# A change to a kernel

A Trainium2 kernel in raw Bass. Each change is traced through the code before it is run; then its result is given, and at the end why.

## The inputs

From the reference program:

~~~python
D_MODEL = 1024
BATCH = 1
SEQ = 512
DEPTH = 1
CHUNK = 64
EPS = 1e-6
NEG_INF = -1e30
CONV_CH = 512
CONV_K = 31
N_Q_HEADS = 8
N_KV_HEADS = 2
HEAD_DIM = 64
Q_GROUP = N_Q_HEADS // N_KV_HEADS
ATTN_WIDTH = N_Q_HEADS * HEAD_DIM
KV_WIDTH = N_KV_HEADS * HEAD_DIM
WINDOW = 128
WINDOW_CHUNKS = WINDOW // CHUNK
BAND = WINDOW_CHUNKS * CHUNK
N_BRANCH = 2
OFF_CONV = 0
OFF_Q = OFF_CONV + 2 * CONV_CH
OFF_K = OFF_Q + ATTN_WIDTH
OFF_V = OFF_K + KV_WIDTH
OFF_GATE = OFF_V + KV_WIDTH
IN_COLS = OFF_GATE + N_BRANCH * D_MODEL
PEER_HEADS = 8
PEER_NKEYS = 128
PEER_N = PEER_NKEYS * PEER_NKEYS
PEER_QDIM = 256
PEER_HALF = PEER_QDIM // 2
PEER_TOPK = 16
PEER_BLOCK = 128
N_MOD = 6
kernel_name = "hybrid_conv_swa_peer_block"
_drawn_inputs = setup_inputs
def setup_inputs(seed: int = 0) -> dict:
    key = jax.random.key(seed)
    ks = jax.random.split(key, 24)
    f32 = jnp.float32
    nrm = lambda k, shape, sc: jax.random.normal(k, shape, f32) * sc
    return {
        "x": nrm(ks[0], (BATCH, SEQ, D_MODEL), 1.0),
        "c": nrm(ks[1], (BATCH, D_MODEL), 1.0),
        "w_ada": nrm(ks[2], (DEPTH, D_MODEL, N_MOD * D_MODEL), D_MODEL ** -0.5),
        "b_ada": nrm(ks[3], (DEPTH, N_MOD * D_MODEL), 0.02),
        "g_norm1": 1.0 + nrm(ks[4], (DEPTH, D_MODEL), 0.02),
        "w_in": nrm(ks[5], (DEPTH, D_MODEL, IN_COLS), D_MODEL ** -0.5),
        "w_dw": nrm(ks[6], (DEPTH, CONV_K, CONV_CH), CONV_K ** -0.5),
        "b_dw": nrm(ks[7], (DEPTH, CONV_CH), 0.02),
        "ln_g": 1.0 + nrm(ks[8], (DEPTH, CONV_CH), 0.02),
        "ln_b": nrm(ks[9], (DEPTH, CONV_CH), 0.02),
        "w_conv_out": nrm(ks[10], (DEPTH, CONV_CH, D_MODEL), CONV_CH ** -0.5),
        "w_attn_out": nrm(ks[11], (DEPTH, ATTN_WIDTH, D_MODEL), ATTN_WIDTH ** -0.5),
        "attn_sinks": nrm(ks[12], (DEPTH, N_Q_HEADS), 0.5),
        "w_out": nrm(ks[13], (DEPTH, D_MODEL, D_MODEL), D_MODEL ** -0.5),
        "g_norm2": 1.0 + nrm(ks[14], (DEPTH, D_MODEL), 0.02),
        "w_pq": nrm(ks[15], (DEPTH, D_MODEL, PEER_HEADS * PEER_QDIM), D_MODEL ** -0.5),
        "sub_keys": nrm(ks[16], (DEPTH, PEER_HEADS, 2, PEER_NKEYS, PEER_HALF), PEER_HALF ** -0.5),
        "peer_u": nrm(ks[17], (DEPTH, PEER_N, D_MODEL), D_MODEL ** -0.5),
        "peer_v": nrm(ks[18], (DEPTH, PEER_N, D_MODEL), PEER_TOPK ** -0.5),
        "g_final": 1.0 + nrm(ks[19], (D_MODEL,), 0.02),
    }
def setup_inputs(seed=0):
    import zlib
    import numpy as np
    out = dict(_drawn_inputs(seed))
    spreads = {}
    factors = {'b_ada': 2.745,
     'g_norm1': 5.462,
     'b_dw': 6.081,
     'ln_g': 27.589,
     'ln_b': 27.118,
     'attn_sinks': 8.0,
     'g_norm2': 16.569,
     'g_final': 7.839}
    for name, (base, spread) in spreads.items():
        noise = np.random.default_rng([zlib.crc32(name.encode()), seed]).standard_normal(out[name].shape)
        drawn = base * np.exp(spread * noise) if base else spread * noise
        out[name] = jnp.asarray(drawn.astype(out[name].dtype))
    for name, factor in factors.items():
        out[name] = (out[name] * factor).astype(out[name].dtype)
    return out
~~~

## The kernel

This version passes the check below. Parts that the changes do not touch are left out, as marked.

~~~python
import math
import numpy as np
import concourse.bass as bass
from concourse import mybir
from contextlib import ExitStack
P = 128
D = 1024
T = 512
KT = D // P
TB = T // P
CT = 4
TAPS = 31
HEADS = 8
# ... lines 14 to 16 left out
PH = 8
NK = 128
# ... lines 19 to 21 left out
DOTS = 8
# ... lines 23 to 25 left out
DT = DB * P
XT = NK
HT = 32
PIECES = DT // HT
PRING = 2
EVERY = 4
EARLY = XT // EVERY
GAP = 11
GROUPS = DT // 4
BODY = 16
LATE = BODY - BODY // EVERY
TURNS = XT // BODY
# ... lines 38 to 49 left out
N_PROJ = N_LN + 2
N_WOUT = N_PROJ + KT
N_RMS2 = N_WOUT + KT
# ... lines 53 to 55 left out
def build(nc, stream, wada, skT, xT, cols, rows, biasd, identd, puT, pu, pv, gmat, hsave, out):
    f32, f32r, i32, u32 = mybir.dt.float32, mybir.dt.float32r, mybir.dt.int32, mybir.dt.uint32
    ALU, ACT, AX = mybir.AluOpType, mybir.ActivationFunctionType, mybir.AxisListType
    NEG = -3.0e38
    with ExitStack() as ctx:
        def sb(name, shape, dt=f32):
            return ctx.enter_context(nc.sbuf_tensor(name, shape, dt))
        def sem(name):
            return ctx.enter_context(nc.semaphore(name))
# ... lines 65 to 77 left out
        hT = big[:, 8 * D:12 * D].rearrange("p (k t) -> p k t", k=KT)
# ... lines 79 to 87 left out
        ones = sb("ones", [P, P])
# ... lines 89 to 93 left out
        std, rstd = stats[:, 0:T], stats[:, T:2 * T]
# ... lines 95 to 105 left out
        sq = att[:, 6 * T:8 * T].rearrange("p (a t) -> p a t", a=2)
# ... lines 107 to 151 left out
        def ada_count(i):
            return 16 * SLOT[:i + 1].count(SLOT[i])
# ... lines 154 to 161 left out
        w_dw = colv[:, 76:76 + CT * TAPS].rearrange("p (m k) -> p m k", m=CT)
        ccol = colv[:, 200:208]
        gfin = rowv[:, HEADS:HEADS + D]
        Q = mid[:, :]
        qh = Q[:, 0:4 * T].rearrange("p (e s t) -> p e s t", e=2, s=2)
        sc = Q[:, 4 * T:4 * T + 2 * 8 * NK].rearrange("p (e r n) -> p e r n", e=2, r=8)
        o1 = 4 * T + 2 * 8 * NK
        sc2 = Q[:, o1:o1 + 8 * NK].rearrange("p (r n) -> p r n", r=8)
# ... lines 170 to 172 left out
        A4 = attnT[:, :, :].rearrange("p m (b h k) -> p m b h k", h=PH, k=TOPK)
        bests, gw, isel, jsel = (A4[:, q] for q in range(4))
        eight = lambda o: att[:, o:o + TB * 2 * TOPK]
        vals, vidx = (eight(o).rearrange("p (b s k) -> p b s k", b=TB, s=2) for o in (0, 128))
# ... lines 177 to 180 left out
        vidx, pos, seg, low4, sh, mask, c15 = (a.bitcast(u32) for a in (vidx, pos, seg, low4, sh, mask, c15))
        diag = sq[:, :, :].rearrange("p a (q c) -> p (a q) c", c=P)
# ... lines 183 to 186 left out
        piece = big[:, 2 * D:10 * D].rearrange("p (a i t) -> p a i t", a=PRING, i=NK)
# ... lines 188 to 195 left out
        graw = att[:, 0:8 * DT].rearrange("p (s h a t) -> p s h a t", s=2, h=PIECES, a=4)
# ... lines 197 to 217 left out
        rden_ready = sem("rden_ready")
        consts = sem("consts")
        cond_ready = sem("cond_ready")
        tile_done = sem("tile_done")
        bank_free = [sem(f"bank_free{b}") for b in range(BANKS)]
# ... lines 223 to 228 stand in the diff
        gates_ready = sem("gates_ready")
        s_done, s_biased = sem("s_done"), sem("s_biased")
        nmx_ready, exp_done, p_ready = sem("nmx_ready"), sem("exp_done"), sem("p_ready")
        pt_done, pt_ready = sem("pt_done"), sem("pt_ready")
        o_done, o_ready = sem("o_done"), sem("o_ready")
        dve_step = sem("dve_step")
        dve_turn = sem("dve_turn")
# ... lines 236 to 240 left out
        sc_done, sc_ready, sc_free = sem("sc_done"), sem("sc_ready"), sem("sc_free")
# ... lines 242 to 247 left out
        piece_out = [sem(f"piece_out{k}") for k in range(PRING)]
# ... lines 249 to 262 left out
        def rest_after(n):
            return (n - GAP) * GROUPS // (EARLY + 1 - GAP) + 1
        def freed(eng, n):
            eng.wait_ge(bank_free[n % BANKS], n // BANKS + 1)
        block = ctx.enter_context(nc.Block())
        @block.sync
        def _(sp):
            sp.dma_start(colv[:, :], cols).then_inc(small_here, 16)
            def load_pair(p):
                if p >= P_WOUT:
                    sp.wait_ge(pair_begun, p + 2)
                elif p >= 4:
                    sp.wait_ge(pair_begun, p - 2)
                sp.dma_start(wring[:, p % 4, :, :, :].rearrange("p a b c -> p (a b c)"), stream[p, :, :]
                             ).then_inc(w_here[p % 4], 16)
            def load_ada(i):
                c = ada_before(i)
                if c in DIRECT:
                    sp.wait_ge(ada_eaten, DIRECT.index(c) + 1)
                elif c >= 0:
                    sp.wait_ge(ada_used, taken(c))
                sp.dma_start(ada_slot(i), wada[i, :, :]).then_inc(ada_here[SLOT[i]], 16)
            sp.dma_start(hT, xT).then_inc(x_here, 16)
            for i in range(2 * KT):
                load_ada(i)
                if i == 0:
                    sp.dma_start(ident[:, :], identd).then_inc(ident_here, 16)
# ... lines 290 to 300 left out
            sp.dma_start(rowv[:, :], rows).then_inc(late_here, 16)
            sp.wait_ge(ada_used, taken(3 * KT - 1))
            sp.dma_start(bias, biasd).then_inc(late_here, 16)
            for p in range(4, P_WOUT):
                load_pair(p)
            sp.wait_ge(s_done, TB * PAIRS)
# ... lines 307 to 318 left out
            sp.wait_ge(ada_used, taken(CHUNKS - 1))
            sp.dma_start(skw, skT).then_inc(skw_here, 16)
            for p in range(P_PQ, STREAM):
                load_pair(p)
            def load_u(n, e):
                sp.dma_start(uraw[:, e, :], puT[bass.ds(n, 1), :, :].rearrange("a p f -> (a p) f")
                             ).then_inc(u_here[e], 16)
            sp.wait_ge(pair_begun, STREAM - 2 + 4 + 1)
            for n in range(2):
                load_u(n, n)
            for n in range(2, GAP + 2):
                sp.wait_ge(ulo_gap, n - 1)
                load_u(n, n % 2)
            for p in range(GROUPS):
                for n in range(GAP, EARLY):
                    if rest_after(n) == p:
                        sp.wait_ge(ulo_early, n - GAP + 1)
                        load_u(n + 2, n % 2)
                if p % 8 == 7:
                    k = p // 8
                    sp.wait_ge(g_taken, p + 1 + 4)
                    sp.dma_start(gmat[k:k + 1, :, :].rearrange("a p f -> (a p) f"),
                                 piece[:, k % PRING, :, :].rearrange("p i t -> p (i t)")
                                 ).then_inc(piece_out[k % PRING], 16)
                if p == GROUPS - 5:
                    sp.wait_ge(piece_out[0], 16 * (PIECES // PRING))
                    sp.wait_ge(piece_out[1], 16 * (PIECES // PRING - 1))
                    for e in range(2):
                        sp.dma_start(vraw[:, e, :, :], pv[2 * e * P:(2 * e + 2) * P, :].rearrange("(a p) f -> p a f", p=P)
                                     ).then_inc(v_here[e], 16)
                    sp.dma_start(graw[:, 1, 0:PIECES - 1, :, :].rearrange("p h a t -> p h (a t)"),
                                 gmat[0:PIECES - 1, :, 0:4 * HT].rearrange("h p f -> p h f")).then_inc(g_here[1], 16)
            def load_v(g, e):
                sp.wait_ge(vlo_ready, g * BODY + 2 * e + 2)
                sp.dma_start(vraw[:, e % 2, :, :],
                             pv[bass.ds((g * BODY + 2 * e) * P, 2 * P), :].rearrange("(a p) f -> p a f", p=P)
                             ).then_inc(v_here[e % 2], 16)
            def load_g(g, q):
                sp.wait_ge(a_ready, g * BODY + 4 * q + 4)
                sp.dma_start(graw[:, (q + 1) % 2, :, :, :].rearrange("p h a t -> p h (a t)"),
                             gmat[:, :, bass.ds((g * BODY + 4 * q) * HT, 4 * HT)].rearrange("h p f -> p h f")
                             ).then_inc(g_here[(q + 1) % 2], 16)
# ... lines 361 to 366 stand in the diff
                        load_v(g, e)
                    for _ in range(1 if e % 2 else 2):
                        if not (last and i >= LATE - 2):
# ... lines 370 to 377 stand in the diff
                load_turn(g)
            for e in range(2):
                sp.wait_ge(h_saved[e], 16 * (TB + 1))
            sp.wait_ge(alo_ready, EVERY * (-(-4 * D // DT)) + 3)
            sp.dma_start(h_tok, hsave.rearrange("p (b d) -> p b d", b=TB)).then_inc(h_here, 16)
            load_turn(TURNS - 1, True)
            for b in range(TB):
                sp.wait_ge(y_out, b + 1)
                sp.dma_start(out[b * P:(b + 1) * P, :], yout[:, b, :]).then_inc(out_done, 16)
            sp.wait_ge(out_done, 16 * TB)
        @block.gpsimd
        def _(pool):
            nc.gpsimd.memset(ones[:, :], 1.0).then_inc(consts, 1)
# ... lines 391 to 393 left out
            nc.gpsimd.iota(iotan[:, :], pattern=[[1, NK]], base=0, channel_multiplier=0,
# ... lines 395 to 399 left out
            nc.gpsimd.sem_inc(sel_free, 1)
            STEPS = 9
            def select_half(h, e, half, done):
                n = [half * 5]
                def pstep(ins):
# ... lines 405 to 407 left out
                    nc.gpsimd.sem_inc(pool_turn, 1)
# ... lines 409 to 412 left out
                for w in (8, 4, 2):
                    pstep(nc.gpsimd.tensor_tensor(x[:, :, :, 0:w], x[:, :, :, 0:w], x[:, :, :, w:2 * w],
                                                  ALU.add))
                i = nc.gpsimd.tensor_tensor(dst[:, :, bass.ds(h, 1), :].rearrange("p b a k -> p b (a k)"),
                                            x[:, :, :, 0], x[:, :, :, 1], ALU.add)
# ... lines 418 to 425 left out
            def rest_gap(n):
                pool.wait_ge(uhi_ready, n + 1)
                nc.gpsimd.sem_inc(pool_turn, 1)
                nc.gpsimd.tensor_tensor(Us[:, n % 2, 1, :], uraw[:, n % 2, :], Us[:, n % 2, 0, :].bitcast(f32),
                                        ALU.subtract).then_inc(ulo_gap, 1)
            with pool.Fori(0, PH // 2 - 2) as h2:
                for e in range(2):
                    select(h2 * 2 + e, e, h2 * (2 * STEPS) + e * STEPS)
            select(PH - 4, 0, (PH - 4) * STEPS)
            rest_gap(0)
            rest_gap(1)
            pool.wait_ge(pos_ready, PH - 2)
            select_half(PH - 3, 1, 0, (PH - 3) * STEPS)
            rest_gap(2)
            select_half(PH - 3, 1, 1, (PH - 3) * STEPS)
            for n in range(3, 5):
                rest_gap(n)
            pool.wait_ge(pos_ready, PH - 1)
            select_half(PH - 2, 0, 0, (PH - 2) * STEPS)
            rest_gap(5)
            select_half(PH - 2, 0, 1, (PH - 2) * STEPS)
            for n in range(6, GAP):
                rest_gap(n)
            def fetch(table, it, r0, first=False):
                for half in range(2):
                    if not first or half:
                        pool.wait_ge(row_used, it * (2 * DOTS) + (r0 + half * DOTS - ROWBUF + 1))
                    nc.gpsimd.tensor_copy(islot[:, half, :], eidx[:, bass.ds(it * (2 * DOTS) + half * DOTS, DOTS)]
                                          ).then_inc(slot_copied, 1)
                    pool.wait_ge(slot_copied, it * 2 + (r0 // DOTS + half + 1))
                    nc.gpsimd.sem_inc(pool_turn, 1)
                    for s in range(DOTS):
                        r = half * DOTS + s
                        if s and not (first and r < ROWBUF):
                            pool.wait_ge(row_used, it * (2 * DOTS) + (r0 + r - ROWBUF + 1))
                            nc.gpsimd.sem_inc(pool_turn, 1)
# ... lines 462 to 466 left out
            for k in range(PRING):
                pool.wait_ge(piece_out[k], 16 * (PIECES // PRING))
# ... lines 469 to 475 left out
        def _(pe):
            def bank(n):
                if n >= BANKS:
                    pe.wait_ge(bank_free[n % BANKS], n // BANKS)
                return ps[:, n % BANKS, :]
            def column_sum(o, sq0, k, count):
                pe.wait_ge(sq_ready, sq0 + k + 1)
                mm = nc.tensor.matmul(o, ones[:, :], sq[:, (sq0 + k) % 2, :], start=(k == 0), stop=(k == count - 1))
                mm.then_inc(sq_used if k < count - 1 else tile_done, 1)
            def column_sums(n, sq0, count):
                o = bank(n)
                for k in range(count):
                    column_sum(o, sq0, k, count)
# ... lines 489 to 533 left out
            for k in range(KT):
                pe.wait_ge(n1lo_ready, k + 1)
                for j in range(2):
                    mm = three(pair[j], j, k, begins=(j == 0 and k == 0))
                    if k == KT - 1:
                        mm.then_inc(tile_done, 1)
            for j in range(2, 2 * P_GATE):
                mm = front_tile(bank(N_CONV + j), j)
                mm.then_inc(tile_done, 1)
# ... lines 543 to 601 left out
            def attn_projection(d):
# ... lines 603 to 610 left out
                mm = product(ps[:, 4 + d % 4, :], lambda k: wring[:, p % 4, d % 2, CT + k, :], lambda k: attnT[:, k, :], CT,
# ... lines 612 to 614 left out
            o = bank(N_LN)
            pe.wait_ge(y_ready, CT)
            mm = product(o, lambda k: ones[:, :], lambda k: y[:, k, :], CT)
            mm.then_inc(tile_done, 1)
            attn_projection(1)
            attn_projection(2)
            column_sums(N_LN + 1, KT, CT)
            for d in range(3, KT):
                attn_projection(d)
            for d in range(KT):
                p = P_PROJ + d // 2
                if d == 0:
                    pe.wait_ge(silu_ready, CT)
                mm = product(bank(N_PROJ + d), lambda k: wring[:, p % 4, d % 2, k, :], lambda k: y[:, k, :], CT,
                             begins=(d % 2 == 0))
                mm.then_inc(tile_done, 1)
            for d in range(KT):
                pe.wait_ge(wout_lo, d + 1)
                o = bank(N_WOUT + d)
                for k in range(KT):
                    if d == 0:
                        pe.wait_ge(merged_lo, k + 1)
                    hi, lo = (wparts[:, d % 2, w, k * P:(k + 1) * P] for w in range(2))
                    for a, b in ((hi, 0), (hi, 1), (lo, 0)):
                        mm = nc.tensor.matmul(o, a, mparts[:, b, k, :], start=(k == 0 and a is hi and b == 0),
                                              stop=(k == KT - 1 and a is lo))
# ... lines 641 to 649 stand in the diff
                for q in range(4):
                    mm = nc.tensor.transpose(ps[:, 6 + i % 2, q * P:(q + 1) * P],
                                             src[:, 4 * half + q, b * P:(b + 1) * P], ident[:, :])
                mm.then_inc(side_done, 1)
            for r in range(2):
                for s in range(4):
                    p = P_PQ + 4 * r + s
                    pe.wait_ge(w_here[p % 4], w_count(p))
                    for j in range(2):
# ... lines 659 to 662 left out
                        mm.then_inc(tile_done, 1)
                        if r == s == j == 0:
                            modulation(5).then_inc(mod_done, 1)
                    if r == s == 0:
                        pe.wait_ge(mod_ready, 5)
                        for half in range(2):
                            for q in range(4):
                                mm = nc.tensor.matmul(ps[:, 6 + half, q * P:(q + 1) * P], ones[:, :],
# ... lines 671 to 674 left out
                    pe.wait_ge(sc_ready, r * 4 + s + 1)
# ... lines 676 to 686 left out
                    transposed(2 + w, hT, w // 2, w % 2)
            for half in range(2):
                transposed(2 + 2 * TB + half, nT, 0, half)
            def hidden(n, e, early=False):
                if not early:
                    pe.wait_ge(ulo_ready, n - (EARLY - 1))
                elif n < GAP:
                    pe.wait_ge(ulo_gap, n + 1)
                else:
                    pe.wait_ge(ulo_early, n - GAP + 1)
                pe.wait_ge(gel_ready, n + 1)
                for k in range(KT):
                    hi, lo = (Us[:, e, w, k * P:(k + 1) * P] for w in range(2))
                    for a, b in ((hi, 0), (hi, 1), (lo, 0)):
                        mm = nc.tensor.matmul(ps[:, 6 + e, 0:DT], a, xs[:, b, k, :],
                                              start=(k == 0 and a is hi and b == 0), stop=(k == KT - 1 and a is lo))
# ... lines 703 to 705 left out
            for n in range(GAP - 1):
                hidden(n, n % 2, True)
            pe.wait_ge(list_in, 1)
            for q, src in enumerate((isel, jsel, gw)):
                o = bank(N_LIST + q)
# ... lines 711 to 713 left out
                mm.then_inc(tile_done, 1)
            hidden(GAP - 1, (GAP - 1) % 2, True)
            for q in range(3):
                freed(pe, N_LIST + q)
            nc.tensor.sem_inc(oh_used, 12)
# ... lines 719 to 740 left out
            def dense_turn(g, last=False, first=False):
                for d in range(BODY):
                    nxt = d + 1
                    if nxt % EVERY != EVERY - 1 and not (last and nxt == BODY):
                        i = nxt - nxt // EVERY
                        hidden(g * LATE + (EARLY + i), i % 2)
                    output(g * BODY + d, d % 2, last and d == BODY - 1, first and d == 0)
# ... lines 748 to 754 left out
        def _(act):
# ... lines 756 to 758 left out
            def squares(src, n0, used, count, need):
                for k in range(count):
                    need(k)
                    if k >= 2:
                        act.wait_ge(sq_used, used + k - 1)
                    f(sq[:, (n0 + k) % 2, :], src(k), ACT.Square).then_inc(sq_ready, 1)
            def root(n, count):
                act.wait_ge(tile_done, n + 1)
# ... lines 767 to 777 left out
            def w_round(j):
                p = j // 2
                act.wait_ge(w_here[p % 4], w_count(p))
                if HIS <= j < 2 * P_GATE + HIS:
                    act.wait_ge(tile_done, N_CONV + j - HIS + 1)
# ... lines 783 to 796 left out
            for j in range(2 * P_GATE):
                n = N_CONV + j
                act.wait_ge(tile_done, n + 1)
                if j < 2 * CT:
                    if j % 2:
                        m = j // 2
                        if m >= 2:
                            freed(act, n - 5)
                        f(sg[:, m % 2, :], ps[:, n % BANKS, :], ACT.Sigmoid).then_inc(bank_free[n % BANKS], 1)
                else:
                    c = j - 2 * CT
# ... lines 808 to 810 left out
                    if c == 0:
                        act.wait_ge(bank_free[n % BANKS], n // BANKS + 1)
                        nc.scalar.sem_inc(vt_ready, 1)
# ... lines 814 to 861 left out
            squares(lambda k: y[:, k, :], KT, KT - 1, CT, lambda k: act.wait_ge(yc_ready, k + 1))
            root(N_LN + 1, CT * P)
            for m in range(CT):
# ... lines 865 to 868 left out
            def wout_round(d):
                p = P_WOUT + d // 2
                act.wait_ge(w_here[p % 4], w_count(p))
                if d >= 2:
                    act.wait_ge(tile_done, N_WOUT + d - 1)
                f(wparts[:, d % 2, 0, :], wring[:, p % 4, d % 2, :, :].rearrange("p k c -> p (k c)"), ACT.Copy
                  ).then_inc(wout_hi, 1)
            for k in range(KT):
                if k == 4:
                    wout_round(0)
                    wout_round(1)
                act.wait_ge(merged, k + 1)
# ... lines 881 to 887 stand in the diff
            for k in range(KT):
                act.wait_ge(n_ready, k + 1)
                f(xs[:, 0, k, :], nT[:, k, P:T], ACT.Copy).then_inc(xhi_ready, 1)
            for half in range(2):
                act.wait_ge(side_done, half + 1)
                f(g2row[:, half * T:(half + 1) * T], ps[:, 6 + half, :], ACT.Copy).then_inc(side_free, 1)
            nc.scalar.sem_inc(sc_ready, 1)
            nc.scalar.sem_inc(sc_free, 2)
            for e in range(2):
                nc.scalar.sem_inc(h_saved[e], 16)
# ... lines 898 to 901 left out
            def two_heads(h2, last=False):
                h = h2 * 2
                for e in range(2):
                    if last:
                        round_u(e, e, 0)
                    for half in range(2):
                        n0 = N_PQ + 2 * e + half
                        act.wait_ge(tile_done, h * 2 + n0 + 1)
# ... lines 910 to 912 left out
                    for c in range(2):
                        i = f(sc[:, e, 4 * c:4 * c + 4, :].rearrange("p r n -> p (r n)"), ps[:, 4 + c, :], ACT.Copy)
                    i.then_inc(sc_ready, 1)
# ... lines 916 to 920 left out
            with act.Fori(0, PH // 2 - 1) as h2:
                two_heads(h2)
            act.wait_ge(xlo_ready, KT)
            nc.scalar.sem_inc(u_done, 2)
            nc.scalar.sem_inc(gel_ready, 2)
            two_heads(PH // 2 - 1, True)
            for half in range(2):
                act.wait_ge(side_done, 3 + 2 * TB + half)
                act.wait_ge(h_saved[half], 16 * (TB + 1))
                f(n_tok[:, half * T:(half + 1) * T], ps[:, 6 + half, :], ACT.Copy).then_inc(side_free, 1)
            def gelu_early(n):
# ... lines 932 to 938 stand in the diff
                    for q in (0, 2):
                        i = N_LIST + q
                        act.wait_ge(tile_done, i + 1)
                        f(lists[:, q, :], ps[:, i % BANKS, 0:DT], ACT.Copy).then_inc(bank_free[i % BANKS], 1)
                gelu_early(n)
                round_u(n + 2, n % 2, (n + 2) // 2)
            nc.scalar.sem_inc(g_taken, 4)
            for i in range(GROUPS):
                c, k = i % 4, i // 8
                if i % 8 == 0 and k >= PRING:
                    act.wait_ge(piece_out[k % PRING], 16 * (k // PRING))
                act.wait_ge(oh_used, i + 1 + 12)
                f(piece[:, k % PRING, :, i % 8 * 4:i % 8 * 4 + 4].rearrange("p i t -> p t i"),
                  ps[:, c, :].rearrange("p (t i) -> p t i", t=4), ACT.Copy).then_inc(g_taken, 1)
                for n in range(GAP, EARLY):
                    if rest_after(n) == i:
                        gelu_early(n)
                        if n >= GAP + 1:
                            round_u(n + 1, (n + 1) % 2, (n + 1) // 2)
            act.wait_ge(g_taken, GROUPS + 4)
            f(graw[:, 1, PIECES - 1, :, :], piece[:, (PIECES - 1) % PRING, 0:4, :], ACT.Copy).then_inc(g_last, 1)
            nc.scalar.sem_inc(ulo_ready, 1)
            nc.scalar.sem_inc(alo_ready, 3)
            nc.scalar.sem_inc(v_done, 2)
            nc.scalar.sem_inc(vlo_ready, 4)
            nc.scalar.sem_inc(a_ready, 8)
            def deviation(b):
                act.wait_ge(y_sum, b + 1)
                f(acc[:, 1, :], yout[:, b, :], ACT.Square, accum_out=ssum[:, b:b + 1]).then_inc(y_sq, 1)
                act.wait_ge(y_sq, b + 1)
                f(sstd[:, b:b + 1], ssum[:, b:b + 1], ACT.Sqrt, bias=eps[:, 0:1], scale=1.0 / D).then_inc(y_std, 1)
            def dense_turn(g, last=False):
                for d in range(BODY):
                    o = g * BODY + d
                    nxt = d + 1
                    if nxt % EVERY != EVERY - 1 and not (last and nxt == BODY):
                        i = nxt - nxt // EVERY
                        round_u(g * LATE + (EARLY + i), i % 2, g * (LATE // 2) + (EARLY + i) // 2)
                    if d % EVERY != EVERY - 1:
                        i = d - d // EVERY
                        act.wait_ge(u_done, g * LATE + (EARLY + i + 1 + 2))
                        before = 3 if d % EVERY < 2 else 2
                        act.wait_ge(alo_ready, o + (1 + 3 - before))
                        f(gel[:, i % 2, :], ps[:, 6 + i % 2, 0:DT], ACT.Gelu).then_inc(gel_ready, 1)
                    act.wait_ge(v_here[d // 2 % 2], g * (BODY * 4) + (d // 4 + 1) * 16)
                    act.wait_ge(v_done, o + 1)
                    f(Vs[:, d % 2, 0, :], vraw[:, d // 2 % 2, d % 2, :], ACT.Copy).then_inc(vhi_ready, 1)
                    if last and d == BODY - 2:
                        deviation(0)
            with act.Fori(0, TURNS // 2) as g:
                dense_turn(g)
            act.wait_ge(dots_ready, SLOTS // DOTS)
            f(act_w[:, :], dots[:, :], ACT.Gelu).then_inc(gelu_ready, 1)
            with act.Fori(TURNS // 2, TURNS - 1) as g:
                dense_turn(g)
            dense_turn(TURNS - 1, True)
# ... lines 995 to 997 left out
        def _(dve):
            v = nc.vector
            count = [0]
            def step(ins):
                count[0] += 1
                ins.then_inc(dve_step, 1)
            def settled():
                dve.wait_ge(dve_step, count[0])
            def scale_rows(stage, between=None):
                n = N_RMS2 if stage else N_RMS1
                freed(dve, n)
                step(v.reciprocal(rstd, std))
                settled()
                for k in range(KT):
                    if stage and k == 0:
                        dve.wait_ge(gate_done, 2 * KT)
                    v.tensor_tensor(nT[:, k, :], hT[:, k, :], rstd, ALU.mult).then_inc(scaled, 1)
# ... lines 1015 to 1018 left out
            def chunk(i):
# ... lines 1020 to 1028 left out
                else:
                    op.then_inc(macc_ready, 1)
                    dve.wait_ge(macc_ready, q + 1)
                    v.sem_inc(ada_used, 1)
# ... lines 1033 to 1035 left out
            def n1_rest(k, at):
                dve.wait_ge(dve_step, at)
# ... lines 1038 to 1043 left out
            def glu(m):
                n = N_CONV + 2 * m
                dve.wait_ge(tile_done, n + 1)
# ... lines 1047 to 1050 left out
            def taps(count):
                for _ in range(count):
# ... lines 1053 to 1062 left out
                    else:
                        dve.wait_ge(dve_step, tap_end[m])
# ... lines 1065 to 1076 left out
            def first_coefficients():
# ... lines 1078 to 1080 left out
                v.scalar_tensor_tensor(coef[:, 0, :], mod[:, KT:2 * KT], 1.0, g1, ALU.add, ALU.mult).then_inc(mod_ready, 1)
# ... lines 1082 to 1113 left out
            for a in range(TB * PAIRS):
# ... lines 1115 to 1123 left out
                v.tensor_tensor(ssb[:, a % 2, :, c0:KEYS], S[:, :, c0:KEYS], bias[:, 2 * m:2 * m + 2, c0:KEYS],
                                ALU.add).then_inc(s_biased, 1)
                dve.wait_ge(s_biased, a + 1)
                step(v.tensor_reduce(mx[:, a % 2, :], ssb[:, a % 2, :, c0:KEYS], axis=AX.X, op=ALU.max))
# ... lines 1128 to 1133 left out
                step(v.tensor_tensor(den[:, a % 2, :], rs[:, a % 2, :], es[:, a % 2, :], ALU.add))
# ... lines 1135 to 1138 left out
            taps(CT * TAPS)
# ... lines 1140 to 1146 left out
            dve.wait_ge(y_ready, CT)
            dve.wait_ge(tile_done, N_LN + 1)
            v.tensor_scalar(rstd, ps[:, N_LN % BANKS, :], 1.0 / (CT * P), None, ALU.mult
                            ).then_inc(bank_free[N_LN % BANKS], 1)
            freed(dve, N_LN)
            for m in range(CT):
# ... lines 1153 to 1156 left out
            freed(dve, N_LN + 1)
            step(v.reciprocal(rstd, std))
            settled()
            dve.wait_ge(yc_ready, CT)
            for m in range(CT):
# ... lines 1162 to 1175 left out
            for d in range(KT):
# ... lines 1177 to 1179 left out
                dve.wait_ge(tile_done, n + 1)
# ... lines 1181 to 1183 left out
                freed(dve, n)
                v.tensor_tensor(gates[:, d, :], gates[:, d, :], gates[:, KT + d, :], ALU.add).then_inc(merged, 1)
                if d >= 1:
                    merged_rest(d - 1)
                if d == 5:
                    wout_rest(0)
                    wout_rest(1)
# ... lines 1191 to 1207 stand in the diff
                if k == 2:
                    dve.wait_ge(mod_done, 3)
                    take_mod(MOD3, 3 * KT, 5 * KT).then_inc(mod_ready, 1)
                    dve.wait_ge(mod_ready, 3)
                    v.scalar_tensor_tensor(coef[:, 1, :], mod[:, 4 * KT:5 * KT], 1.0, g2, ALU.add, ALU.mult
# ... lines 1213 to 1215 left out
            step(take_mod(MOD3, 5 * KT, 6 * KT))
            settled()
            for k in range(KT):
                i = v.tensor_scalar(diag[:, k, :], ident[:, :], mod[:, 5 * KT + k:5 * KT + k + 1], None, ALU.mult)
            i.then_inc(mod_ready, 1)
            step(v.memset(c15, 15))
            base = count[0]
            per = [0]
# ... lines 1224 to 1231 stand in the diff
                dve.wait_ge(sel_free, h + 1)
                for half in range(2):
                    i = v.tensor_tensor(hot[:, half].rearrange("p b k a -> p (b k) a"),
                                        posa[:, half].rearrange("p b k -> p (b k)").unsqueeze(2)
                                        .broadcast_to([P, TB * TOPK, TOPK]),
# ... lines 1237 to 1269 stand in the diff
                        hstep(v.tensor_tensor(
# ... lines 1271 to 1310 stand in the diff
            dve.wait_ge(pos_ready, PH)
            for half in range(2):
                step(v.tensor_tensor(hot[:, half], hot[:, half], vidf[1][:, :, half, :].unsqueeze(2)
                                     .broadcast_to([P, TB, TOPK, TOPK]), ALU.mult))
            settled()
            for half, dst in enumerate((isel, jsel)):
                step(v.tensor_reduce(dst[:, :, PH - 1, :], hot[:, half], axis=AX.X, op=ALU.add))
            dve.wait_ge(sm_exp, 1)
            gv = gw.rearrange("p b h k -> p (b h) k")
            step(v.tensor_reduce(gsum[:, :], gv, axis=AX.X, op=ALU.add))
            settled()
            step(v.reciprocal(gsum[:, :], gsum[:, :]))
            settled()
            dve.wait_ge(sel_free, PH)
            v.tensor_tensor(gv, gv, gsum[:, :].unsqueeze(2).broadcast_to([P, TB * PH, TOPK]), ALU.mult
                            ).then_inc(list_in, 1)
            v.scalar_tensor_tensor(eidx[:, :], isel[:, 0, :, :].rearrange("p h k -> p (h k)"), float(NK),
                                   jsel[:, 0, :, :].rearrange("p h k -> p (h k)"), ALU.mult, ALU.add
                                   ).then_inc(idx_ready, 1)
            dve.wait_ge(tile_done, N_LIST + 2)
            v.tensor_copy(lists[:, 1, :], ps[:, (N_LIST + 1) % BANKS, 0:DT]).then_inc(bank_free[(N_LIST + 1) % BANKS], 1)
            for q in range(3):
                freed(dve, N_LIST + q)
# ... lines 1334 to 1337 left out
            for i in range(GROUPS):
# ... lines 1339 to 1347 left out
                for n in range(GAP, EARLY):
# ... lines 1349 to 1356 left out
            def weigh(g, d):
                o, a = g * BODY + d, d % 2
                if d % EVERY == EVERY - 1:
                    act_t = early[:, bass.ds(g * (BODY // EVERY) + d // EVERY, 1), :].rearrange("p a t -> p (a t)")
# ... lines 1361 to 1365 left out
                ga = act_t.rearrange("p (h t) -> p h t", h=PIECES)
# ... lines 1367 to 1369 left out
                v.sem_inc(dve_turn, 1)
# ... lines 1371 to 1377 left out
            def dot(g, s):
                dve.wait_ge(row_here[s % ROWBUF], g * (16 * DOTS // ROWBUF) + (s // ROWBUF + 1) * 16)
                v.tensor_tensor_reduce(out=row[:, s % ROWBUF, :], in0=row[:, s % ROWBUF, :], in1=n_tok, scale=1.0, scalar=0.0,
                                       op0=ALU.mult, op1=ALU.add, accum_out=dot1[:, s:s + 1]).then_inc(row_used, 1)
            def dots_out(g):
                dve.wait_ge(row_used, g * DOTS + DOTS)
                v.tensor_copy(dots[:, bass.ds(g * DOTS, DOTS)], dot1[:, :]).then_inc(dots_ready, 1)
                dve.wait_ge(dots_ready, g + 1)
            def add_row(g, s):
                half = TURNS // 2
# ... lines 1388 to 1390 left out
                v.scalar_tensor_tensor(acc[:, s % 2, :], row[:, s % ROWBUF, :],
                                       act_w[:, bass.ds(g * ADDS + (s - half * ADDS), 1)],
                                       acc[:, s % 2, :], ALU.mult, ALU.add).then_inc(row_used, 1)
            def residual(b):
# ... lines 1395 to 1399 left out
                step(v.tensor_tensor(yout[:, b, :], src, g2row, ALU.mult))
                settled()
                v.tensor_tensor(yout[:, b, :], yout[:, b, :], h_tok[:, b, :], ALU.add).then_inc(y_sum, 1)
            def norm(b):
                dve.wait_ge(y_std, b + 1)
                step(v.reciprocal(srstd[:, b:b + 1], sstd[:, b:b + 1]))
# ... lines 1406 to 1419 stand in the diff
                            dots_out(g * 4 + d // 4)
                    elif not last:
                        for s in range(ADDS * d // BODY, ADDS * (d + 1) // BODY):
                            add_row(g, s)
                    else:
                        left = SLOTS - ADDS * (TURNS // 2 - 1)
                        for s in range(2 * d, min(2 * d + 2, left)):
                            add_row(g, s)
                        if d == BODY - 5:
                            dve.wait_ge(row_used, 2 * SLOTS)
                            step(v.tensor_tensor(acc[:, 0, :], acc[:, 0, :], acc[:, 1, :], ALU.add))
                            dve.wait_ge(h_here, 16)
                        if d == BODY - 4:
# ... lines 1433 to 1439 stand in the diff
            dve.wait_ge(gelu_ready, 1)
            step(v.tensor_tensor(act_w[:, :], act_w[:, :], gw[:, 0, :, :].rearrange("p h k -> p (h k)"), ALU.mult))
            settled()
            with dve.Fori(TURNS // 2, TURNS - 1) as g:
                dense_turn(g, add_row)
            dense_turn(TURNS - 1, add_row, True)
# ... lines 1446 to 1462 left out
def kernel(x, c, w_ada, b_ada, g_norm1, w_in, w_dw, b_dw, ln_g, ln_b, w_conv_out, w_attn_out, attn_sinks, w_out,
# ... lines 1464 to 1467 left out
    A = np.asarray
# ... lines 1469 to 1478 left out
    cols = np.concatenate([col(b_ada), col(g_norm1), col(g_norm2), col(b_dw), col(ln_g), col(ln_b),
                           A(w_dw)[0].T.reshape(CT, P, TAPS).transpose(1, 0, 2).reshape(P, -1), col(c)], 1)
    rows = np.broadcast_to(np.concatenate([A(attn_sinks)[0][pair], A(g_final)])[None], (P, HEADS + D))
    hidden_order = ([n for n in range(XT) if n % EVERY == EVERY - 1] + [n for n in range(XT) if n % EVERY != EVERY - 1])
    arrays = {
        "stream": stream, "wada": A(w_ada)[0].reshape(KT, P, MODS, D).transpose(2, 0, 1, 3).reshape(MODS * KT, P, D),
        "skT": A(sub_keys)[0].reshape(2 * PH, NK, P).transpose(2, 0, 1),
        "xT": A(x)[0].T.reshape(KT, P, T).transpose(1, 0, 2),
        "cols": cols, "rows": rows, "biasd": slope_bias(), "identd": np.eye(P, dtype=np.float32),
# ... lines 1488 to 1494 left out
    gmat = nc.dram_tensor("gmat", (PIECES, P, NK * HT), _mybir.dt.float32, kind="Internal").ap()
# ... lines 1496 to 1499 left out
~~~

## The check

Each version is built for the chip and then run in the instruction-level simulator with its race detector on. The run must end, and the outputs must be finite and agree with the reference within bounds. A version can fail by a data race, a semaphore race, a deadlock, NaN or inf, wrong values, a read of memory that it has not written, or a refusal by the build. The simulator fills memory that was never written with NaN and refuses most reads of bytes that still belong to an earlier tile.

## Change 1, to the kernel above

~~~diff
--- before.py
+++ after.py
@@ -223,6 +223,7 @@
         mod_done = sem("mod_done")
         mod_ready = sem("mod_ready")
         sq_ready, sq_used = sem("sq_ready"), sem("sq_used")
+        sum_ready = sem("sum_ready")
         scaled = sem("scaled")
         n_ready = sem("n_ready")
         gate_done, gate_taken = sem("gate_done"), sem("gate_taken")
@@ -361,6 +362,9 @@
             def load_turn(g, last=False, first=False):
                 i = 0
                 for e in range(BODY // 2):
+                    if first and e == 2:
+                        for k in range(PRING):
+                            sp.wait_ge(piece_out[k], 16 * (PIECES // PRING))
                     if e % 2 == 0 and not (first and e == 0):
                         load_g(g, e // 2)
                     if not (first and e < 2):
@@ -370,8 +374,6 @@
                             sp.wait_ge(ulo_ready, g * LATE + i + 1)
                             load_u(g * LATE + (EARLY + 2 + i), i % 2)
                         i += 1
-            for k in range(PRING):
-                sp.wait_ge(piece_out[k], 16 * (PIECES // PRING))
             sp.wait_ge(ulo_early, EARLY - GAP + 1)
             load_turn(0, first=True)
             with sp.Fori(1, TURNS - 1) as g:
@@ -641,9 +643,10 @@
                         if d % 2 == 0 and k == 0 and a is hi and b == 0:
                             mm.then_inc(pair_begun, 1)
                 mm.then_inc(tile_done, 1)
-            column_sums(N_RMS2, KT + CT, KT)
             pe.wait_ge(attn_merged, KT)
             modulation(3)
+            pe.wait_ge(sum_ready, KT - 1)
+            nc.tensor.matmul(bank(N_RMS2), ones[:, :], std, start=True, stop=True).then_inc(tile_done, 1)
             modulation(4).then_inc(mod_done, 1)
             def transposed(i, src, b, half):
                 pe.wait_ge(side_free, i - 1)
@@ -881,7 +884,11 @@
                 f(mparts[:, 0, k, :], gates[:, k, :], ACT.Copy).then_inc(merged_hi, 1)
             for d in range(2, KT):
                 wout_round(d)
-            squares(lambda k: hT[:, k, :], KT + CT, KT + CT - 2, KT, lambda k: freed(act, N_WOUT + k))
+            for k in range(KT):
+                freed(act, N_WOUT + k)
+                if k >= 2:
+                    act.wait_ge(sum_ready, max(k - 2, 1))
+                f(sq[:, k % 2, :], hT[:, k, :], ACT.Square).then_inc(sq_ready, 1)
             root(N_RMS2, D)
             act.wait_ge(mod_ready, 4)
             modulate()
@@ -932,7 +939,7 @@
                 act.wait_ge(u_done, n + 1 + 2)
                 f(early[:, n, :], ps[:, 6 + n % 2, 0:DT], ACT.Gelu).then_inc(gel_ready, 1)
             for n in range(GAP):
-                if n == GAP - 2:
+                if n == GAP - 4:
                     act.wait_ge(sm_in, 1)
                     f(gw[:, :, :, :], gw[:, :, :, :], ACT.Exp).then_inc(sm_exp, 1)
                 if n == GAP - 1:
@@ -1191,17 +1198,25 @@
                 if d < 6:
                     chunk(4 * KT + d)
             merged_rest(KT - 1)
+            def sum_square(k):
+                dve.wait_ge(sq_ready, KT + CT + k + 1)
+                if k > 1:
+                    dve.wait_ge(sum_ready, k - 1)
+                v.tensor_tensor(std, sq[:, 0, :] if k == 1 else std, sq[:, k % 2, :], ALU.add).then_inc(sum_ready, 1)
             dve.wait_ge(mod_ready, 2)
             for d in range(KT):
                 n = N_WOUT + d
                 dve.wait_ge(tile_done, n + 1)
                 v.scalar_tensor_tensor(hT[:, d, :], ps[:, n % BANKS, :], mod[:, 2 * KT + d:2 * KT + d + 1], hT[:, d, :],
                                        ALU.mult, ALU.add).then_inc(bank_free[n % BANKS], 1)
+                if d >= 2:
+                    sum_square(d - 1)
                 if d + 2 < KT:
                     wout_rest(d + 2)
                 if d < 5:
                     chunk(5 * KT - 2 + 2 * d)
                     chunk(5 * KT - 2 + 2 * d + 1)
+            sum_square(KT - 1)
             for k in range(4, KT):
                 freed(dve, N_WOUT + k)
             def second_coefficients(k):
@@ -1224,8 +1239,8 @@
             def hstep(ins, h):
                 per[0] += 1
                 ins.then_inc(dve_step, 1)
-            def hsettled(h, e, k):
-                dve.wait_ge(dve_step, h * k + base + per[0])
+            def hsettled(h, lag=0):
+                dve.wait_ge(dve_step, h * STEPS + base + (per[0] - lag))
                 v.sem_inc(dve_turn, 1)
             STEPS = 72
             def one_hot(h):
@@ -1237,33 +1252,32 @@
                                         iotan[:, 1 - half:1 - half + TOPK].unsqueeze(1)
                                         .broadcast_to([P, TB * TOPK, TOPK]), ALU.is_equal)
                 i.then_inc(pos_ready, 1)
+            ROWS = [(b, half) for b in range(TB) for half in range(2)]
+            def first_max(e, i):
+                b, half = ROWS[i]
+                return v.max(vals[:, b, half, 0:8], sc[:, e, i, :])
             def two_heads(h2, last=False):
                 h = h2 * 2
                 per[0] = 0
                 for e in range(2):
-                    start = per[0]
-                    dve.wait_ge(sc_ready, h + e + 2)
-                    v.sem_inc(dve_turn, 1)
-                    for b in range(TB):
-                        for half in range(2):
-                            hstep(v.max(vals[:, b, half, 0:8], sc[:, e, 2 * b + half, :]), h)
-                    hsettled(h, e, STEPS)
-                    for b in range(TB):
-                        for half in range(2):
-                            hstep(v.match_replace(out=sc2[:, 2 * b + half, :], in_to_replace=vals[:, b, half, 0:8],
-                                                  in_values=sc[:, e, 2 * b + half, :], imm_value=NEG), h)
-                            hstep(v.max_index(out=vidx[:, b, half, 0:8], in_max=vals[:, b, half, 0:8],
-                                              in_values=sc[:, e, 2 * b + half, :]), h)
-                    hsettled(h, e, STEPS)
-                    for b in range(TB):
-                        for half in range(2):
-                            hstep(v.max(vals[:, b, half, 8:16], sc2[:, 2 * b + half, :]), h)
-                    hsettled(h, e, STEPS)
-                    for b in range(TB):
-                        for half in range(2):
-                            i = v.max_index(out=vidx[:, b, half, 8:16], in_max=vals[:, b, half, 8:16],
-                                            in_values=sc2[:, 2 * b + half, :])
-                            hstep(i, h)
+                    final = last and e == 1
+                    hsettled(h)
+                    for i, (b, half) in enumerate(ROWS):
+                        hstep(v.match_replace(out=sc2[:, i, :], in_to_replace=vals[:, b, half, 0:8],
+                                              in_values=sc[:, e, i, :], imm_value=NEG), h)
+                        hstep(v.max_index(out=vidx[:, b, half, 0:8], in_max=vals[:, b, half, 0:8],
+                                          in_values=sc[:, e, i, :]), h)
+                    hsettled(h, 8)
+                    for i, (b, half) in enumerate(ROWS):
+                        if i == 4:
+                            hsettled(h, 4)
+                        hstep(v.max(vals[:, b, half, 8:16], sc2[:, i, :]), h)
+                    hsettled(h, 4)
+                    for i, (b, half) in enumerate(ROWS):
+                        if i == 4:
+                            hsettled(h, 4)
+                        hstep(v.max_index(out=vidx[:, b, half, 8:16], in_max=vals[:, b, half, 8:16],
+                                          in_values=sc2[:, i, :]), h)
                     for s in range(5):
                         na, nb = min(1 << s, TOPK - (1 << s) + 1), TOPK >> s
                         a0 = (1 << s) - 1
@@ -1271,40 +1285,60 @@
                             cand[:, :, 16 * s:16 * s + na * nb].rearrange("p t (a b) -> p t a b", a=na),
                             vals[:, :, 0, a0:a0 + na].unsqueeze(3).broadcast_to([P, TB, na, nb]),
                             vals[:, :, 1, 0:nb].unsqueeze(2).broadcast_to([P, TB, na, nb]), ALU.add), h)
-                    hsettled(h, e, STEPS)
+                    hsettled(h, 5)
                     v.tensor_copy(vidf[e], vidx).then_inc(sc_free, 1)
+                    hsettled(h)
                     for b in range(TB):
                         hstep(v.max(best[:, b, 0:8], cand[:, b, :]), h)
-                    hsettled(h, e, STEPS)
+                    hsettled(h, 2)
                     for b in range(TB):
+                        if b == 2:
+                            hsettled(h, 4)
                         hstep(v.match_replace(out=cand2[:, b, :], in_to_replace=best[:, b, 0:8],
                                               in_values=cand[:, b, :], imm_value=NEG), h)
                         hstep(v.max_index(out=pos[:, b, 0:8], in_max=best[:, b, 0:8], in_values=cand[:, b, :]), h)
-                    hsettled(h, e, STEPS)
+                    hsettled(h, 4)
                     for b in range(TB):
+                        if b == 2:
+                            hsettled(h, 2)
                         hstep(v.max(best[:, b, 8:16], cand2[:, b, :]), h)
-                    hsettled(h, e, STEPS)
+                    hsettled(h, 2)
                     for b in range(TB):
+                        if b == 2:
+                            hsettled(h, 2)
                         hstep(v.max_index(out=pos[:, b, 8:16], in_max=best[:, b, 8:16], in_values=cand2[:, b, :]), h)
                     hstep(v.tensor_copy(bests[:, :, bass.ds(h + e, 1), :].rearrange("p b a k -> p b (a k)"),
                                         best[:, :, :]), h)
-                    hsettled(h, e, STEPS)
+                    def ahead(i0, i1):
+                        if not final:
+                            for i in range(i0, i1):
+                                hstep(first_max((e + 1) % 2, i), h)
+                            return i1 - i0
+                        return 0
+                    if not final:
+                        dve.wait_ge(sc_ready, h + e + 3)
+                        v.sem_inc(dve_turn, 1)
+                    hsettled(h, 1)
                     hstep(v.tensor_scalar(seg, pos, 4, None, ALU.logical_shift_right), h)
                     hstep(v.tensor_scalar(low4, pos, 15, 16, ALU.bitwise_and, ALU.bitwise_or), h)
-                    hsettled(h, e, STEPS)
+                    hsettled(h, ahead(0, 2))
                     hstep(v.tensor_scalar(sh, seg, -1.0, 4.0, ALU.mult, ALU.add), h)
                     hstep(v.tensor_tensor(mask, c15, seg, ALU.logical_shift_right), h)
-                    hsettled(h, e, STEPS)
+                    hsettled(h, ahead(2, 4))
                     hstep(v.tensor_tensor(posa[:, 0], low4, sh, ALU.logical_shift_right), h)
                     hstep(v.tensor_tensor(posa[:, 1], pos, mask, ALU.bitwise_and), h)
-                    hsettled(h, e, STEPS)
-                    if not (last and e == 1):
+                    hsettled(h, ahead(4, 8))
+                    if not final:
                         one_hot(h + e)
-                assert per[0] == 2 * STEPS, per
+                assert per[0] == 2 * STEPS - 8 * last, per
+            dve.wait_ge(sc_ready, 2)
+            for i in range(8):
+                step(first_max(0, i))
+            base = count[0]
             with dve.Fori(0, PH // 2 - 1) as h2:
                 two_heads(h2)
             two_heads(PH // 2 - 1, True)
-            count[0] = base + PH * STEPS
+            count[0] = base + PH * STEPS - 8
             v.tensor_tensor(gw, bests, bests[:, :, :, 0:1].broadcast_to([P, TB, PH, TOPK]), ALU.subtract
                             ).then_inc(sm_in, 1)
             one_hot(PH - 1)
@@ -1406,14 +1440,19 @@
                 settled()
                 v.scalar_tensor_tensor(yout[:, b, :], yout[:, b, :], srstd[:, b:b + 1], gfin, ALU.mult, ALU.mult
                                        ).then_inc(y_out, 1)
-            def dense_turn(g, rows, last=False):
+            def dense_turn(g, rows, last=False, first=False):
                 for d in range(BODY):
                     nxt = d + 1
                     if nxt % EVERY != EVERY - 1 and not (last and nxt == BODY):
                         i = nxt - nxt // EVERY
                         rest_u(g * LATE + (EARLY + i), i % 2)
                     weigh(g, d)
-                    if rows is dot:
+                    if first:
+                        for s in range(4 * DOTS * max(d - 2, 0) // (BODY - 2), 4 * DOTS * max(d - 1, 0) // (BODY - 2)):
+                            dot(s // DOTS, s % DOTS)
+                            if s % DOTS == DOTS - 1:
+                                dots_out(s // DOTS)
+                    elif rows is dot:
                         for s in (2 * (d % 4), 2 * (d % 4) + 1):
                             dot(g * 4 + d // 4, s)
                         if d % 4 == 3:
@@ -1433,7 +1472,8 @@
                             residual(0)
                         if d == BODY - 2:
                             norm(0)
-            with dve.Fori(0, TURNS // 2) as g:
+            dense_turn(0, dot, first=True)
+            with dve.Fori(1, TURNS // 2) as g:
                 dense_turn(g, dot)
             step(v.memset(acc[:, 0, :], 0.0))
             step(v.memset(acc[:, 1, :], 0.0))
~~~

### Trace

1. The diff, hunk by hunk.
   - A new semaphore `sum_ready`.
   - SP: the two `piece_out` waits move from before `load_turn(0, first=True)` into it, at `first and e == 2`, ahead of the first `load_g`.
   - PE: `column_sums(N_RMS2, KT + CT, KT)` goes. One matmul of `ones` by `std` into `bank(N_RMS2)` replaces it after `modulation(3)`, behind `sum_ready >= KT - 1`.
   - ACT: `squares(...)` over hT becomes a loop that writes `sq[:, k % 2, :]`, waits on `sum_ready` from k = 2, and increments `sq_ready`.
   - ACT: the softmax Exp moves from n = GAP-2 to n = GAP-4.
   - DVE: `sum_square(k)` adds squares into `std`. It is called inside the w_out loop at d >= 2 and once after it.
   - DVE: `hsettled` takes a lag. The selection in `two_heads` is reordered, with `first_max` run ahead into the next head.
   - DVE: `dense_turn` gains `first`, turn 0 is peeled, and the Fori starts at 1.

2. Counting of `sum_ready`. `sum_square(k)` runs for k = 1..6 at d = 2..7, then for k = 7, giving seven increments. PE waits for KT-1 = 7, so the count matches. The call for k waits `sum_ready >= k - 1`, which is the previous sum, so the read-modify-write of `std` on DVE is ordered by a semaphore.

3. Ring of `sq`. May ACT overwrite a slot before DVE has read it? At k = 2, slot 0 needs the first sum: `max(0, 1)` = 1. At k = 3, slot 1 needs the first sum too: `max(1, 1)` = 1. At k = 4, slot 0 holds square 2, read by the second sum: 2. At k = 7, slot 1 holds square 5, read by the fifth sum: 5. Each is exact. For k = 0 and 1 the earlier reader is PE's layer-norm sum, and `root(N_LN + 1, ...)` has already waited for that tile. `sq_ready` stands at KT + CT = 12 before this loop, so `KT + CT + k + 1` = 14 for k = 1 means both squares exist.

4. `std` bytes. The previous reader is DVE's `step(v.reciprocal(rstd, std))` followed by `settled()`, so the new write comes after it. The next writer is ACT in `root(N_RMS2, D)`, behind the tile's `tile_done`, which the new matmul increments. The operands are SBUF tensors of [128,128] and [128,512], and the output is one bank of 512 fp32. The Trainium skill's PSUM page allows 512 output columns per matmul. No fault shows here.

5. Placement of the new DVE wait. Before this change DVE's w_out loop waited on no square. Now at d = 2 it executes `sum_square(1)` before `wout_rest(4)`, and that call waits `sq_ready >= 14`. Who raises it to 14? ACT does, with the squares of k = 0 and 1. These stand after `for d in range(2, KT): wout_round(d)` in ACT's stream, so every round through 7 must come first. Can the rounds finish while DVE stands at d = 2?

6. The rounds by hand. `wout_round(d)` contains `act.wait_ge(tile_done, N_WOUT + d - 1)`.
   - Round 2 needs N_WOUT+1, which is output tile 0.
   - Round 5 needs N_WOUT+4, which is tile 3.
   - Round 6 needs N_WOUT+5, which is tile 4.
   - Round 7 needs N_WOUT+6, which is tile 5.

   On PE, tile d starts behind `pe.wait_ge(wout_lo, d + 1)`, so tile 4 needs `wout_lo >= 5`.

7. `wout_lo` at that moment. The body of `wout_rest` is left out. Its printed calls are `wout_rest(0)` and `wout_rest(1)` at d == 5 of the merge loop, then `wout_rest(d + 2)` for d = 0..5 of this loop. That is eight calls for PE's eight thresholds, and each call makes the low part of one tile. When DVE reaches `sum_square(1)`, calls 0, 1, 2 (d = 0) and 3 (d = 1) are done, so `wout_lo` is 4. Tile 4 needs `wout_rest(4)`, the next statement after `sum_square(1)` at d = 2.

8. The cycle closes. DVE at d = 2 waits for ACT's square 1. ACT waits in `wout_round(6)` for `tile_done >= N_WOUT + 5`. PE has finished tiles 0 to 3, leaving the count at N_WOUT+4, and waits at tile 4 for `wout_lo >= 5`. DVE would supply that only after `sum_square(1)`. Could another increment break it? `tile_done` is numbered in order, and DVE's own `dve.wait_ge(tile_done, n + 1)` uses the same numbering, so no spare count exists. PE's other `tile_done` work follows this loop. `sq_ready` is raised on ACT only, and ACT is in order. Nothing here depends on timing.

9. Remaining places, briefly. SP: `load_g` at e = 2 is the first `gmat` read after the moved waits. The `load_v` and `load_u` calls before it read `pv` and `puT`, not `gmat`, and the earlier partial `gmat` load has its own `piece_out` waits. That move looks sound.

10. Selection counts. A head makes 8 + 16 + 8 + 8 + 5 + 4 + 8 + 4 + 4 + 1 + 2 + 2 + 2 = 72 steps with the `first_max` rows included. The last head lacks 8, which agrees with the `assert` and with `count[0] = base + PH * STEPS - 8`.

11. The `sc_ready` thresholds: `h + e + 3` is one more than the removed `h + e + 2`, for the head ahead, and the prologue's 2 serves head 0. The peeled first turn issues dots for s up to 4 * 8 * 14 // 14 = 32 at d = 15, so all 32 are covered.

12. Weighing. The cycle of steps 5 to 8 binds on every schedule and stands in the w_out stage, before selection and the dense turns run. Nothing found earlier in the stream fails. The forecast is that DVE, ACT and PE block on one another there and the run never ends.

Verdict before the run: it deadlocks (chance of passing: 3 in 100).

### Result

The version deadlocked.

~~~text
DeadlockException: Deadlock detected!
simulate(): machine quiescent with 16 timeline(s) still parked — deadlock:
  core 0 I-182: parked on SemWait { wait: SyncWait { sync_type: semaphore, id: 127, ant_name: Some("ada_used"), wait_mode: sem_ge_imm, wait_value: Some(40), wait_reg: None }, receive_overhead_ns: 0 }
  core 0 I-2566: parked on SemWait { wait: SyncWait { sync_type: semaphore, id: 167, ant_name: Some("wout_lo"), wait_mode: sem_ge_imm, wait_value: Some(5), wait_reg: None }, receive_overhead_ns: 12 }
  core 0 I-644: parked on SemWait { wait: SyncWait { sync_type: semaphore, id: 182, ant_name: Some("xhi_ready"), wait_mode: sem_ge_imm, wait_value: Some(1), wait_reg: None }, receive_overhead_ns: 35 }
  core 0 I-6855: parked on SemWait { wait: SyncWait { sync_type: semaphore, id: 136, ant_name: Some("tile_done"), wait_mode: sem_ge_imm, wait_value: Some(30), wait_reg: None }, receive_overhead_ns: 8 }
[cut]
~~~

## Trying a fix

Steps 5 to 8 found it: `wout_lo` 5 is PE's wait at tile 4, and `tile_done` 30 is likely ACT's `wout_round(6)`. DVE's `sq_ready` wait lies in the cut. Sums must follow `wout_rest(5)`, which lets tile 5 and round 7 finish.

~~~diff
--- before.py
+++ after.py
@@ -1210,6 +1210,6 @@
                 v.scalar_tensor_tensor(hT[:, d, :], ps[:, n % BANKS, :], mod[:, 2 * KT + d:2 * KT + d + 1], hT[:, d, :],
                                        ALU.mult, ALU.add).then_inc(bank_free[n % BANKS], 1)
-                if d >= 2:
-                    sum_square(d - 1)
+                if d >= 4:
+                    sum_square(d - 3)
                 if d + 2 < KT:
                     wout_rest(d + 2)
@@ -1217,5 +1217,6 @@
                     chunk(5 * KT - 2 + 2 * d)
                     chunk(5 * KT - 2 + 2 * d + 1)
-            sum_square(KT - 1)
+            for k in range(KT - 3, KT):
+                sum_square(k)
             for k in range(4, KT):
                 freed(dve, N_WOUT + k)
~~~

At d = 4 the calls `wout_rest(0)` to `wout_rest(5)` are behind DVE, so PE can finish tile 5, ACT can pass round 7, and the squares come without DVE. Sums 1 to 4 run in the loop and 5 to 7 after it: still seven, in order, with the `sq` ring's thresholds unchanged. The remaining risk is a second fault in the reordered selection or the peeled dense turn, which the first run never reached; their printed lags and counts agree. Chance of passing: 82 in 100.

The patched version passed the check.

The run confirms that the patched version passes; it was not run on a chip. The patch cures the cycle and keeps seven sums, but sums 1 to 4 start two tiles later and sums 5 and 6 leave the loop; sum 7 already stood after it. That "the squares come without DVE" holds at d = 4 only for squares 0 and 1, which are what sum 1 needs: from k = 2 on, ACT waits for `sum_ready`, which DVE raises. "Sums must follow `wout_rest(5)`" holds only while ACT's squares stand after all rounds. That `tile_done` 30 belongs to round 6 rests on the left-out value of N_WOUT. DVE's own parked line is not printed; the patch, which moves only the calls of `sum_square`, bears out that DVE stood in `sum_square(1)`.

## Why change 1 failed

The deciding rule: each engine executes its waits in its own stream's order, so a new wait also holds back everything behind it. Before the change DVE's w_out loop waited on no square, and ACT's late squares fed only PE, after its output tiles.

A chip would hang too, since the Trainium skill's hang page lists unsatisfiable semaphore waits as a cause.

The trace in hindsight. The forecast was right, and steps 5 to 8 decided it. Step 9 has a false detail: it speaks of `load_v` calls before the first `load_g`, but in the first turn `if not (first and e < 2)` skips `load_v` until after that `load_g`, so only `load_u` calls stand before it; the conclusion of step 9 holds. Step 7 rests on the left-out body of `wout_rest` raising `wout_lo` once per call; the parked wait at 5 agrees with that. The moved Exp at `GAP - 4` was listed in step 1 but never traced; the patched version keeps it, along with the moved `piece_out` waits, the reordered selection and the peeled turn, so in the simulator those raise no fault.

To carry over. When a change adds a wait to an engine whose later work the awaited engine needs, directly or through a third engine, check where in the other engine's stream the awaited increments stand, and whether any wait ahead of them needs work that the new wait now blocks.
